# A change to a kernel

A Trainium2 kernel in Tile. Each change is traced through the code before it is run; then its result is given, and at the end why.

## The inputs

From the reference program:

~~~python
D_MODEL = 2048
BATCH = 1
SEQ = 256
DEPTH = 1
MEM_LEN = 256
RMS_EPS = 1e-6
MLSTM_HEADS = 4
MLSTM_WIDTH = D_MODEL // 2
MLSTM_V_DIM = MLSTM_WIDTH // MLSTM_HEADS
MLSTM_QK_DIM = MLSTM_V_DIM // 2
MLSTM_QK_WIDTH = MLSTM_HEADS * MLSTM_QK_DIM
MLSTM_CHUNK = 64
GATE_SOFTCAP = 15.0
RWKV_WIDTH = D_MODEL // 2
RWKV_HEAD = 64
RWKV_HEADS = RWKV_WIDTH // RWKV_HEAD
RWKV_DECAY_RANK = 64
RWKV_A_RANK = 64
RWKV_GATE_RANK = 160
RWKV_GN_EPS = 64e-5
MLSTM_COLS = (MLSTM_QK_WIDTH, MLSTM_QK_WIDTH, MLSTM_WIDTH, MLSTM_WIDTH, MLSTM_HEADS, MLSTM_HEADS)
RWKV_COLS = (RWKV_WIDTH, RWKV_WIDTH, RWKV_WIDTH, RWKV_DECAY_RANK, RWKV_A_RANK, RWKV_GATE_RANK)
MLSTM_TOTAL = sum(MLSTM_COLS)
RWKV_TOTAL = sum(RWKV_COLS)
GATE_TOTAL = 2 * D_MODEL
IN_COLS = MLSTM_TOTAL + RWKV_TOTAL + GATE_TOTAL
XATTN_HEADS = 4
XATTN_HEAD_DIM = 128
XATTN_WIDTH = XATTN_HEADS * XATTN_HEAD_DIM
D_FF = 4 * D_MODEL
CONV_WIDTH = 3
kernel_name = "hybrid_mlstm_rwkv7_gated_xattn_convffn"
~~~

The reference program's inputs, by name, type and shape:

~~~text
x: float32 [1, 256, 2048]
mem: float32 [1, 256, 2048]
mix_pre_norm: float32 [1, 2048]
w_in: float32 [1, 2048, 10536]
mlstm_b_i: float32 [1, 4]
mlstm_b_f: float32 [1, 4]
mlstm_head_norm: float32 [1, 1024]
rwkv_mu: float32 [1, 3360]
rwkv_w0: float32 [1, 1024]
rwkv_w_up: float32 [1, 64, 1024]
rwkv_a0: float32 [1, 1024]
rwkv_a_up: float32 [1, 64, 1024]
rwkv_g_up: float32 [1, 160, 1024]
rwkv_k_k: float32 [1, 1024]
rwkv_k_a: float32 [1, 1024]
rwkv_r_k: float32 [1, 16, 64]
rwkv_ln_g: float32 [1, 1024]
rwkv_ln_b: float32 [1, 1024]
w_branch_a: float32 [1, 1024, 2048]
w_branch_b: float32 [1, 1024, 2048]
w_mix_out: float32 [1, 2048, 2048]
mix_post_norm: float32 [1, 2048]
xattn_pre_norm: float32 [1, 2048]
mem_norm: float32 [1, 2048]
xattn_wq: float32 [1, 2048, 512]
xattn_wkv: float32 [1, 2048, 1024]
xattn_wo: float32 [1, 512, 2048]
xattn_post_norm: float32 [1, 2048]
ffn_pre_norm: float32 [1, 2048]
ffn_w_up: float32 [1, 2048, 16384]
ffn_conv_w: float32 [1, 3, 16384]
ffn_conv_b: float32 [1, 16384]
ffn_w_down: float32 [1, 8192, 2048]
ffn_post_norm: float32 [1, 2048]
~~~

## The kernel

This version passes the check below. Parts that the changes do not touch are left out, as marked.

~~~python
import math
from contextlib import ExitStack
import numpy as np
import concourse.bass as bass
import concourse.tile as tile
from concourse import mybir
F32 = mybir.dt.float32
F32R = mybir.dt.float32r
AF = mybir.ActivationFunctionType
ALU = mybir.AluOpType
AX = mybir.AxisListType
P = 128
D = 2048
S = 256
KD = D // P
EPS = 1e-6
GN_EPS = 64e-5
CAP = 15.0
DECAY = -math.exp(-0.5)
DFF = 8192
_COLS = [
    ("mixg", 16), ("xg", 16), ("mg", 16), ("fg", 16), ("hn", 8), ("mu", 27),
# ... lines 23 to 25 left out
PC = {}
# ... lines 27 to 30 left out
NPAR = _o
_CC = [("id", 128), ("sm", 64), ("im", 64), ("bd", 64)]
CC = {}
# ... lines 34 to 37 left out
NCON = _o
class Meter:
    def __init__(self, eng, fixed, per):
        self.eng, self.fixed, self.per, self.spent = eng, fixed, per, 0.0
    def __getattr__(self, name):
        f = getattr(self.eng, name)
        if name == "dma_start":
            return f
        def call(out, *a, **k):
            n = 1
            for w in out.shape[1:]:
                n *= w
            self.spent += self.fixed + self.per * n
            return f(out, *a, **k)
        return call
class Spread:
    RATE_D, RATE_A, CAP, DEBT = 790.0, 820.0, 1200.0, -700.0
    def __init__(self, act, dve):
        self.act, self.dve = act, dve
        self.bulk, self.back, self.chains = [], [], []
        self.cd = self.ca = 0.0
        self.tick = 0
    def _piece(self, s):
        d0, a0 = self.dve.spent, self.act.spent
        try:
            next(s["gen"])
        except StopIteration:
            s["done"] = True
        self.cd -= self.dve.spent - d0
        self.ca -= self.act.spent - a0
        if s["done"]:
            for l in (self.bulk, self.back, self.chains):
                if s in l:
                    l.remove(s)
    def add(self, gen, chain=0, phase=0, back=False, ahead_of=None):
        s = {"gen": gen, "done": False, "gap": chain, "next": self.tick + phase}
        if ahead_of in self.back:
            self.back.insert(self.back.index(ahead_of), s)
        else:
            (self.chains if chain else self.back if back else self.bulk).append(s)
        return s
    def own(self, gen):
        return {"gen": gen, "done": False}
    def half(self, front=False):
        self.tick += 1
        self.front = front
        self.cd = min(max(self.cd, self.DEBT) + self.RATE_D, self.CAP)
        self.ca = min(max(self.ca, self.DEBT) + self.RATE_A, self.CAP)
        for s in self.bulk[:1] + self.back[:2]:
            if self.cd > 0 and self.ca > 0 and not s["done"]:
                had = self.cd, self.ca
                self._piece(s)
                if (self.cd, self.ca) != had:
                    break
        for s in list(self.chains):
            if self.tick >= s["next"] and self.cd > -700 and self.ca > -700:
                self._piece(s)
                s["next"] = self.tick + s["gap"]
    def until(self, s, ready):
        while not ready():
            self._piece(s)
    def patience(self, s, n):
        for _ in range(n):
            if s["done"]:
                break
            yield
        self.need(s)
    def need(self, s):
        while s and not s["done"]:
            if s in self.bulk:
                self._piece(self.bulk[0])
            elif s in self.back:
                self._piece(self.back[0])
            else:
                self._piece(s)
def layer(tc, d, dbg=None):
    with ExitStack() as ctx:
        ctx.enter_context(tc.manual_schedule())
        _layer(ctx, tc, tc.nc, d, dbg or (lambda n, t: None))
def _layer(ctx, tc, nc, d, dbg):
    act, dve = Meter(nc.scalar, 200.0, 0.83), Meter(nc.vector, 130.0, 1.04)
    pool, pe, sp = nc.gpsimd, nc.tensor, nc.sync
    side = Spread(act, dve)
    cp = ctx.enter_context(tc.tile_pool(name="cp", bufs=1))
    wp = ctx.enter_context(tc.tile_pool(name="wp", bufs=4))
    mp = ctx.enter_context(tc.tile_pool(name="mp", bufs=1))
    pp = ctx.enter_context(tc.tile_pool(name="pp", bufs=4, space=bass.MemoryType.PSUM))
    def U(name, shape=None, dt=F32):
        return mp.tile(shape or [P, 8, S], dt, tag="U", bufs=7, name=name)
    def T2(name, shape=None, dt=F32):
        return mp.tile(shape or [P, 2, S], dt, tag="T2", bufs=6, name=name)
    def big(name, shape=None, dt=F32):
        return mp.tile(shape or [P, KD, S], dt, tag="big", bufs=2, name=name)
    def hT(name):
        return mp.tile([P, 2, KD, S], F32R, tag="hT", bufs=1, name=name)
    def C(name, tag, shape=None, dt=F32):
        return mp.tile(shape or [P, S], dt, tag=tag, bufs=1, name=name)
    def small(name, shape, bufs=2):
        return mp.tile(shape, F32, tag="sm_" + name, bufs=bufs, name=name)
    def acc(name, shape=None):
        return pp.tile(shape or [P, 512], F32, tag="acc", bufs=4, name=name)
    def aux(name, shape=None):
        return pp.tile(shape or [P, 512], F32, tag="aux", bufs=4, name=name)
    def mm(out, lhsT, rhs, start=True, stop=True):
        pe.matmul(out, lhsT, rhs, start=start, stop=stop, skip_group_check=True)
    def keep_warm(n):
        q = aux("warm", [P, P])
        for _ in range(n):
            mm(q, ones.broadcast_to((P, P)), ones.broadcast_to((P, P)))
    x0 = [U("x0"), U("x1")]
    xq = [x0[c // 4][:, c % 4 * 2:c % 4 * 2 + 2] for c in range(8)]
    par = cp.tile([P, NPAR], F32, name="par")
    act.dma_start(par[:, 0:16], d["par"][:, 0:16])
    act.dma_start(par[:, 16:NPAR], d["par"][:, 16:NPAR])
    con = cp.tile([P, NCON], F32, name="con")
    up = C("up", "bg0", [P, 1024])
    def pcol(n, i=0, w=1):
        return par[:, PC[n] + i:PC[n] + i + w]
    def ccol(n, w, o=0):
        return con[:, CC[n] + o:CC[n] + o + w]
    ident = ccol("id", 128)
    E2 = [slice(0, 64), slice(64, 128)]
    mhalf = cp.tile([P, 16], F32, name="mhalf")
    pool.memset(mhalf, -0.5)
    act.activation(mhalf[:, 0:1], mhalf[:, 0:1], AF.Copy)
    epsc = mhalf[:, 15:16]
    pool.memset(epsc, EPS)
    ones = cp.tile([P, 1], F32, name="ones")
    pool.memset(ones, 1.0)
    bones = cp.tile([P, P], F32R, name="bones")
    bf = C("bf", "ysb0", [P, P])
    pool.memset(bf, 0.0)
    for e in range(2):
        pool.memset(bf[E2[e], e * 64:e * 64 + 64], 1.0)
    pool.tensor_copy(bones, bf)
    seg = C("seg", "m1")
    pool.memset(seg, 1.0)
    pool.memset(seg[:, 0:S:64], 0.0)
    om = cp.tile([P, 27], F32, name="om")
    oka = cp.tile([P, 8], F32, name="oka")
    def rstd_of(out, ss, n, eps=EPS):
        v = small("var", [P, 8])[:, 0:out.shape[1]]
        dve.tensor_scalar(v, ss, 1.0 / n, eps, op0=ALU.mult, op1=ALU.add)
        pool.tensor_tensor(out, v, mhalf[:, 0:out.shape[1]], op=ALU.pow)
    def tables(name):
        nc.scalar.preload_act_table_set(name)
        act.spent += 1280.0
    def split(hi, lo, src):
        act.copy(hi, src)
        dve.tensor_sub(lo, src, hi)
    def split_gain(hi, lo, src, g):
        act.activation(hi, src, AF.Identity, scale=g)
        dve.scalar_tensor_tensor(lo, src, g, hi, op0=ALU.mult, op1=ALU.subtract)
    def halves(ap):
        return ap.rearrange("p k (b a) -> p k a b" if len(ap.shape) == 3 else "p (b a) -> p a b", a=2)
    def apart(ap):
        return ap.rearrange("p k (a b) -> p k a b" if len(ap.shape) == 3 else "p (a b) -> p a b", a=2)
    def turns(ap):
        return ap.rearrange("p (a b) -> p b a", a=2)
    def xsplit(hi, lo, src):
        split(apart(hi), apart(lo), halves(src))
    def xsplit_gain(hi, lo, src, g):
        split_gain(apart(hi), apart(lo), halves(src), g)
    def times(out, ps, row):
        if len(ps.shape) == 3:
            row = bc(row, ps.shape[1])
        dve.tensor_mul(apart(out), halves(ps), apart(row))
    def bc(ap, n):
        return ap.unsqueeze(1).broadcast_to((ap.shape[0], n, ap.shape[1]))
    class Stat:
        def __init__(self, name, tag="ysb1", sq="au"):
            self.name, self.tag, self.sq = name, tag, sq
            self.rc = cp.tile([P, 2], F32, name=name + "_c")
            self.n = 0
            self.done = False
        def start(self):
            self.acc = C(self.name, self.tag, [P, 2, S])
        def square(self):
            return C("sq", f"{self.sq}{self.n % 2}", [P, 2, S])
        def add(self, src):
            if self.n == 0:
                self.start()
                act.activation(self.acc, src, AF.Square)
            else:
                q = self.square()
                act.activation(q, src, AF.Square)
                dve.tensor_add(self.acc, self.acc, q)
            self.n += 1
        def fold(self):
            dve.tensor_add(self.acc[:, 0], self.acc[:, 0], self.acc[:, 1])
            self.parts = [self.acc[:, 0]]
        def last(self, src, tag, meanwhile):
            q, sq = aux("st", [P, S]), C("sql", tag, [P, 2, S])
            every = ones.broadcast_to((P, P))
            mm(q, every, self.parts[0], stop=False)
            for j in range(2):
                act.activation(sq[:, j], src[:, j], AF.Square)
                mm(q, every, sq[:, j], start=False, stop=j == 1)
            meanwhile()
            self.root(q)
            self.done = True
        def root(self, q):
            self.rb = cp.tile([P, S], F32, tag="strb", bufs=1, name=self.name + "_b")
            act.activation(self.rb, q, AF.Ln, scale=1.0 / D, bias=epsc)
            act.activation(self.rb, self.rb, AF.Exp, scale=-0.5)
        def column(self):
            q = aux("st", [P, 2])
            for i, v in enumerate(self.parts):
                for t in range(2):
                    mm(q[:, t:t + 1], v[:, t * P:(t + 1) * P], ones, start=(i == 0 and t == 0),
                       stop=(i == len(self.parts) - 1))
            rstd_of(self.rc, q, D)
            self.done = True
        def rows(self, n, m):
            self.fold()
            for _ in range(n):
                yield
            while not side.front:
                yield
            q = aux("st", [P, S])
            mm(q, ones.broadcast_to((P, P)), self.parts[0])
            self.root(q)
            for _ in range(m):
                yield
            self.done = True
        def row(self):
            q = aux("stb", [P, S])
            for t in range(2):
                mm(q[:, t * P:(t + 1) * P], self.rc[:, t:t + 1].broadcast_to((P, P)), ident)
            return q
        def column_of_sums(self, n=1, m=1, front=False):
            self.fold()
            for _ in range(n):
                yield
            while front and not side.front:
                yield
            self.column()
            self.done = False
            for _ in range(m):
                yield
            self.done = True
        def finish(self, n=2):
            yield from self.column_of_sums(n - 1, n, True)
            self.rb = cp.tile([P, S], F32, tag="strb", bufs=1, name=self.name + "_b")
            dve.tensor_copy(self.rb, self.row())
            yield
    blocks = []
    def block(kind, srcs, xs, evac, before=None, cols=512, pool_=None, pre=None, bankwise=False, tail=0,
              two=False, wide=None):
        blocks.append(dict(kind=kind, srcs=srcs, xs=xs, evac=evac, before=before, cols=cols,
                           pool=pool_ or acc, pre=pre, task=None, bankwise=bankwise, tail=tail, two=two, wide=wide is not None, xw=wide))
        return blocks[-1]
    class Feed:
        def __init__(self):
            self.src = [s for b in blocks for s in b["srcs"]]
            self.raw, self.st, self.nd, self.ns, self.nl = {}, {}, 0, 0, 0
            self.sm = wsm
        def dma(self, upto):
            while self.nd <= min(upto, len(self.src) - 1):
                s = self.src[self.nd]
                if self.nd < 8:
                    r = self.sm[self.nd // 4][:, self.nd % 4]
                else:
                    r = wp.tile(list(s.shape), F32, tag="raw", bufs=3, name="raw")
                sp.dma_start(r, s)
                self.raw[self.nd] = r
                self.nd += 1
        def staged(self, name, r):
            w = wp.tile([P, 1024], F32R, tag=name, bufs=5, name=name)
            k, c = r.shape[1:]
            return w[:, 0:k * c].rearrange("p (k c) -> p k c", k=k)
        def hi(self, upto):
            while self.ns <= min(upto, len(self.src) - 1):
                self.dma(self.ns)
                r = self.raw[self.ns]
                wh = self.staged("wh", r)
                nc.scalar.copy(wh, r)
                self.st[self.ns] = [wh, None]
                self.ns += 1
        def first(self):
            r, wh, wl = self.raw.pop(0), self.staged("wh", self.src[0]), self.staged("wl", self.src[0])
            nc.vector.tensor_copy(wh[:, 0], r[:, 0])
            for kj in range(2):
                x_split(0, kj)
                if kj:
                    nc.scalar.copy(wh[:, 1], r[:, 1])
                nc.vector.tensor_sub(wl[:, kj], r[:, kj], wh[:, kj])
            self.st[0] = [wh, wl]
            self.ns = self.nl = 1
        def lo(self, upto):
            self.hi(upto)
            while self.nl <= min(upto, len(self.src) - 1):
                r = self.raw.pop(self.nl)
                wl = self.staged("wl", r)
                nc.vector.tensor_sub(wl, r, self.st[self.nl][0])
                self.st[self.nl][1] = wl
                self.nl += 1
    def tm_products(o, t, c, wx, first, last):
        wh, wl, xh, xl = wx
        t = slice(t // P * P, t // P * P + P)
        wh, wl = (w[:, c:c + 512].rearrange("p (a b) -> p b a", a=2) for w in (wh, wl))
        mm(o, xh[:, t], wh, start=first, stop=False)
        mm(o, xl[:, t], wh, start=False, stop=False)
        mm(o, xh[:, t], wl, start=False, stop=last)
    def run():
# ... lines 343 to 348 left out
        for b in blocks:
# ... lines 350 to 356 left out
            elif b["kind"] == "fm":
                banks = [b["pool"]("fm", [P, 2, S]) for _ in range((nm + 1) // 2 * (1 + b["two"]))]
            else:
                banks = [b["pool"]("tm") for _ in range(2 * (b["cols"] // 512))]
            nk = sum(s.shape[1] for s in b["srcs"]) // (1 + b["two"])
            k = 0
            nt = len(b["srcs"]) if b["bankwise"] else b["tail"]
            if nt:
                b["srcs"], tail = b["srcs"][:-nt], b["srcs"][-nt:]
            for ci, s in enumerate(b["srcs"]):
                second = b["two"] and ci % 2
                if second:
                    k -= s.shape[1]
                if b["pre"]:
                    b["pre"](ci, feed)
                feed.lo(i + 1)
                side.half(True)
                side.more = lambda: feed.hi(i + 2)
                ahead = b["xs"](k)
                feed.lo(i + 3)
                feed.dma(i + 6)
                wh, wl = feed.st.pop(i)
                for kj in range(s.shape[1]):
                    xh, xl = b["xs"](k) if kj else ahead
                    first, last = k == 0, k == nk - 1
                    if b["wide"]:
# ... lines 383 to 387 left out
                    elif b["kind"] == "fm":
                        xh, xl = turns(xh), turns(xl)
                        for m in range(nm):
                            o = banks[second * 2 + m // 2][:, m % 2]
                            a, c = (w[:, kj, m * P:(m + 1) * P] for w in (wh, wl))
                            mm(o, a, xh, start=(first and m % 2 == 0), stop=False)
                            if not (b["two"] and ci == 0 and first):
                                mm(o, a, xl, start=False, stop=False)
                            mm(o, c, xh, start=False, stop=last)
                        if b["two"] and ci == 0 and first:
                            for m in range(nm):
                                mm(banks[m // 2][:, m % 2], wh[:, kj, m * P:(m + 1) * P], xl, start=False, stop=False)
                    else:
                        for g, o in enumerate(banks):
                            tm_products(o, g * P * 512 // b["cols"], g * 512 % b["cols"], (wh[:, kj], wl[:, kj], xh, xl),
                                        first, last)
                            if len(banks) == 4 and g == 1:
                                side.half()
                    k += 1
                    if kj + 1 < s.shape[1] and (not b["wide"] or kj % 2):
                        side.half()
                i += 1
            if nt:
                feed.lo(i + nt - 1)
                steps = []
                for s in tail:
                    w = feed.st.pop(i)
                    for kj in range(s.shape[1]):
                        steps.append((w, kj) + tuple(b["xs"](k)))
                        k += 1
                    i += 1
                for g, o in enumerate(banks):
                    for si, (w, kj, xh, xl) in enumerate(steps):
                        if b["kind"] == "tm":
                            tm_products(o, g * P * 512 // b["cols"], g * 512 % b["cols"], (w[0][:, kj], w[1][:, kj], xh, xl),
                                        False, si == len(steps) - 1)
                        for m in range(2 if b["kind"] == "fm" else 0):
                            a, c = (v[:, kj, (g * 2 + m) * P:(g * 2 + m + 1) * P] for v in w)
                            mm(o[:, m], a, turns(xh), start=(b["bankwise"] and si == 0 and m == 0), stop=False)
                            mm(o[:, m], a, turns(xl), start=False, stop=False)
                            mm(o[:, m], c, turns(xh), start=False, stop=si == len(steps) - 1)
# ... lines 429 to 435 left out
    def W(name, blk):
        return [d[name][blk, c] for c in range(d[name].shape[1])]
# ... lines 438 to 440 left out
    xs0 = lambda k: (hh[:, k], hl[:, k])
    st0 = Stat("st0")
    def x_split(c, j):
        split_gain(hh[:, c * 2 + j], hl[:, c * 2 + j], xq[c][:, j], pcol("mixg", c * 2 + j))
    def x_piece(c):
        for j in range(2):
            x_split(c, j)
    def x_load(c):
        sp.dma_start(xq[c], d["x"][:, c * 2:c * 2 + 2])
    def pre_sm(ci, feed):
# ... lines 451 to 456 left out
        if ci + 3 < 8:
            x_piece(ci + 3)
        else:
            for c in range((ci - 5) * 2, (ci - 5) * 2 + 2):
                st0.add(xq[c])
        if ci == 4:
            sp.dma_start(con, d["con"])
    def pre_r0(ci, feed):
        if ci == 0:
            sp.dma_start(up[0:64], d["w_up"])
        if ci == 1:
            sp.dma_start(up[64:128], d["a_up"])
    M, tasks = {}, {}
    flip = [0]
    def PR():
        flip[0] += 1
        if flip[0] % 2:
            M["pr"] = C("pr", "bg1", [P, 2, 2, S])
        return M["pr"][:, 1 - flip[0] % 2]
    def shiftmix(out, pr, mi, rows=slice(0, P)):
        act.activation(out[rows], pr[rows], AF.Copy, scale=om[rows, mi:mi + 1])
        dve.scalar_tensor_tensor(out[rows, 1:S], pr[rows, 0:S - 1], pcol("mu", mi)[rows], out[rows, 1:S],
                                 op0=ALU.mult, op1=ALU.add)
    def sm_evac(ps):
        dve.tensor_scalar(om, pcol("mu", 0, 27), -1.0, 1.0, op0=ALU.mult, op1=ALU.add)
        dve.tensor_scalar(oka, pcol("ka", 0, 8), -1.0, 1.0, op0=ALU.mult, op1=ALU.add)
        for c in (6, 7):
            st0.add(xq[c])
            yield
        yield from st0.finish(3)
        pr = PR()
        times(pr, ps[0], st0.rb)
        wa, gl = C("wa", "m0"), T2("gl")
        gl0, gl1 = gl[:, 0], gl[:, 1]
# ... lines 491 to 493 left out
        pr = PR()
        times(pr[:, 0], ps[1][:, 0], st0.rb)
        shiftmix(gl1, pr[:, 0], 26, slice(0, 32))
        R = [T2("rows") for _ in range(4)]
        M["rows"] = R
        tasks["gates"] = side.add(gates(), chain=1)
        act.copy(R[0][0:4, 0], pr[32:36, 0])
        act.copy(R[0][0:4, 1], pr[64:68, 0])
        act.activation(wa[0:64], wa[0:64], AF.Tanh)
        tasks["smr"] = side.add(sm_rest(wa, gl0, gl1), back=True)
        yield
    def sm_rest(wa, gl0, gl1):
# ... lines 506 to 538 left out
    cols = cp.tile([P, 8, 4], F32, name="cols")
    enm = cp.tile([P, 2, 4], F32, name="enm")
    IS, YQ, YF = 6, 2, 2
    CI = {(0, 0): 0, (0, 1): 1, (0, 2): 2, (0, 3): 3, (1, 2): 4, (1, 3): 5}
    id4 = cp.tile([4, 4], F32R, name="id4")
    def gates():
        act.copy(id4, con[0:4, 0:4])
        RT = M["rows"]
        R = [RT[i // 2][0:4, i % 2] for i in range(8)]
# ... lines 548 to 568 left out
        bl = b4[:, :, 63]
        wsum = small("wsum", [4, 6, 4], bufs=1)
        mpv = small("mpv", [4, 4], bufs=1)
        csr = {1: R4[2], 2: R4[3], 3: fr}
        def as_they_are(dq):
            for c in range(dq, 2 * (dq // 2) + 2):
                pool.tensor_copy(csr[dq][:, c], cl4[:, c])
# ... lines 576 to 639 left out
    pce = cp.tile([P, 8, 4], F32, name="pce")
    def r_evac(hf):
        def gen(ps):
            if hf == 0:
                M["rr"] = U("rr")
            for g in range(2):
                pr = PR()
                times(pr, ps[g], st0.rb)
                yield
                for j in range(2):
                    p = hf * 4 + g * 2 + j
                    shiftmix(M["rr"][:, p], pr[:, j], p)
                yield
        return gen
    def k_evac(hf):
        def gen(ps):
# ... lines 656 to 659 left out
            for g in range(2):
                pr = PR()
                times(pr, ps[g], st0.rb)
                yield
                for j in range(2):
# ... lines 665 to 667 left out
            for g in range(2):
                tasks["k"] = side.add(k_group(hf * 4 + g * 2), back=True)
            if hf == 1:
                tasks["inv"] = side.add(inverses(), back=True)
        return gen
    def k_group(p0):
        yield from side.patience(tasks["smr"], 60)
        KR, BK, at, lw, rr = M["KR"], M["BK"], M["at"], M["lw"], M["rr"]
        ss = slice(p0, p0 + 2)
        yield from side.patience(tasks["gates"], 60)
        if p0 == 0:
            tables("natural_log_exp_and_others")
        if p0 % 4:
            kt = U("kt", [P, 4, 2, S])
            k2, kk, nr, ep = (kt[:, i] for i in range(4))
        else:
            kt = [C("kt", f"au{i}", [P, 2, 2, S]) for i in range(2)]
            k2, kk, nr, ep = (kt[i // 2][:, i % 2] for i in range(4))
        kr = BK.rearrange("p a c s t -> p a (c s t)")[:, ss, 0:S]
# ... lines 687 to 693 left out
        act.activation(nr, kk, AF.Square)
        q = yield from head_sums("ssk", nr)
        dve.tensor_scalar(nr, q, 1e-24, None, op0=ALU.max)
        act.activation(ep, cum, AF.Exp, scale=DECAY)
# ... lines 698 to 721 left out
    def head_sums(name, v):
        h, l = T2("hsh", dt=F32R), T2("hsl", dt=F32R)
        yield
        split(h, l, v)
        for _ in range(6):
            yield
        q = aux(name, [P, 2, S])
        for j in range(2):
            mm(q[:, j], bones, h[:, j], stop=False)
            mm(q[:, j], bones, l[:, j], start=False)
        return q
    def inverses():
        yield from side.patience(tasks["k"], 60)
        KR, BK = M["KR"], M["BK"]
        flat = lambda v: v.rearrange("p a b -> p (a b)")
        L = C("L", "au0", [P, 32, 32])
# ... lines 738 to 753 left out
        A = C("A", "au1", [P, 32, 32])
# ... lines 755 to 772 left out
        dve.transpose(flat(M["cmt"][:, 1]), flat(Lt))
        M["inv"] = True
        start_rwkv()
        yield
    def start_rwkv():
        if M.get("inv") and ("v", 0) in M and ("v", 1) in M and 0 not in tasks:
            tasks[0] = tasks[1] = side.add(together([rwkv(0), rwkv(1)]), chain=3, phase=4)
    def together(gens):
        while gens:
            for g in list(gens):
                try:
                    next(g)
                except StopIteration:
                    gens.remove(g)
            yield
    def v_evac(hf):
        def gen(ps):
            if hf == 0:
                M["vT"], M["vt"] = U("vT"), U("vt", [P, 2, 1024])
            for g in range(2):
                p0 = hf * 4 + g * 2
                pr = PR()
                times(pr, ps[g], st0.rb)
                yield
                for j in range(2):
# ... lines 798 to 801 left out
            for t in range(2):
# ... lines 803 to 806 left out
                yield
            M["v", hf] = True
            start_rwkv()
            tasks["bon", hf] = side.add(bonus(hf), back=True)
        return gen
    def bonus(hf):
        yield from side.patience(tasks["k"], 60)
        M["bv"] = M["vT"]
        for g in range(2):
            p0 = hf * 4 + g * 2
            q = yield from head_sums("bon", M["rr"][:, p0:p0 + 2])
            dve.tensor_mul(M["bv"][:, p0:p0 + 2], q, M["vT"][:, p0:p0 + 2])
            yield
    T = [cp.tile([P, 4, 64], F32, name=f"T{hf}") for hf in range(2)]
    def rwkv(hf):
        KR, BK = M["KR"], M["BK"]
# ... lines 823 to 826 left out
        def heads():
            for j in range(4):
                for e in range(2):
                    yield j, e
        ysb = None
        for c in range(4):
# ... lines 833 to 837 left out
            if c < 3:
# ... lines 839 to 842 left out
                yield
            au = C("au", f"au{hf}", [P, 2, 2, 4, 64])
            ab, uv = au[:, 0], au[:, 1]
            qs = [aux("gram", [P, 4, 128]) for _ in range(2)]
            for j, e in heads():
# ... lines 848 to 904 left out
            if c < 3:
                pcb = pce[:, p0:p0 + 4, c].unsqueeze(2).broadcast_to((P, 4, 64))
                if c:
                    dve.tensor_add(T[hf], T[hf], q2)
                    dve.tensor_mul(T[hf], T[hf], pcb)
                else:
                    dve.tensor_mul(T[hf], q2, pcb)
            yield
# ... lines 913 to 924 left out
            bg = C("bg", f"bg{hf}", [P, 2, 512])
            sq = bg[:, 0].rearrange("p (a b) -> p a b", a=8)
            act.activation(sq, y, AF.Square)
            var = small("gv", [P, 8])
            dve.tensor_reduce(var, sq, axis=AX.X, op=ALU.add)
            r = small("gr", [P, 8])
            rstd_of(r, var, 64, GN_EPS)
# ... lines 932 to 944 left out
            yield
        M["r", hf] = True
        if ("r", 1 - hf) in M:
            tasks["hb"] = side.add(hb_split(), back=True)
    def q_evac(i):
        def gen(ps):
            if i == 0:
                yield from side.patience(tasks["k"], 12)
                M["qk"] = U("qk")
            qk = M["qk"]
            for g in range(2):
                o = qk[:, i * 4 + g * 2:i * 4 + g * 2 + 2]
                times(o, ps[g], st0.rb)
                yield
            if i == 1:
# ... lines 960 to 970 left out
    def vm_evac(n):
        def gen(ps):
            if n == 0:
                M["vm"] = U("vm", [P, 2, 1024])
            for t in range(2):
                act.activation(M["vm"][:, t, n * 512:(n + 1) * 512], ps[t], AF.Copy, scale=st0.rc[:, t:t + 1])
            yield
        return gen
    def o_evac(n):
        def gen(ps):
            if n == 0:
                side.need(tasks["bon", 1])
                M["so"] = U("so", [P, 2, 1024])
            for t in range(2):
                act.activation(M["so"][:, t, n * 512:(n + 1) * 512], ps[t], AF.Sigmoid, scale=st0.rc[:, t:t + 1])
            yield
            if n == 1:
                yield from mlstm()
        return gen
    def mlstm():
# ... lines 991 to 994 left out
        for t in range(2):
            js = [0] if t == 0 else [0, 1]
            qd = aux("den", [P, 4])
            pws = pw[:, :, 0:128]
# ... lines 999 to 1040 left out
    def hb_split():
        side.need(o1["task"])
        gl0, gl1 = M["gl"]
        gup = [C("gup", f"au{i}", [P, 2, 512]) for i in range(2)]
        for i, w in enumerate(gup):
            pool.dma_start(w[:, 0], d["g_up"][0:128, i * 512:i * 512 + 512])
# ... lines 1047 to 1056 left out
        for p2 in range(4):
            if p2 % 2 == 0:
                w = gup[p2 // 2]
                wh, wl = C("gwh", "bg0", [P, 2, 512], F32R), C("gwl", "bg1", [P, 512], F32R)
                split(wh[:, 0], wl, w[:, 0])
                act.copy(wh[0:32, 1], w[0:32, 1])
# ... lines 1063 to 1074 left out
            dve.tensor_mul(M["bv"][:, s2], M["bv"][:, s2], q)
            split(hb[0][:, s2], hb[1][:, s2], M["bv"][:, s2])
            yield
    def gate_evac(i, cb):
        def gen(ps):
            sg = M["sg", i, cb] = [T2("sg", [P, 512]) for _ in range(2)]
            for t in range(2):
                act.activation(sg[t], ps[t], AF.Sigmoid, scale=st0.rc[:, t:t + 1])
                yield
        return gen
    def br_evac(i, cb):
        def gen(ps):
            sg = M["sg", i, cb]
            if cb == 0 and i == 0:
                M["pa"] = [U("pa0", [P, D]), U("pa1", [P, D])]
            if cb == 0 and i == 1:
                M["mg"] = [big("mgh", dt=F32R), big("mgl", dt=F32R)]
            for t in range(2):
                pa = M["pa"][t][:, cb * 512:cb * 512 + 512]
                if i == 0:
                    dve.tensor_mul(pa, ps[t], sg[t])
                else:
                    dve.tensor_mul(sg[t], ps[t], sg[t])
                    dve.tensor_add(sg[t], sg[t], pa)
                yield
            if i == 0:
                return
            yield
            for t in range(2):
                q = aux("mT", [P, 4, P])
                for j in range(4):
                    pe.transpose(q[:, j], sg[t][:, j * P:(j + 1) * P], ident)
                mg = [apart(M["mg"][j][:, cb * 4:cb * 4 + 4])[:, :, :, t * 64:t * 64 + 64] for j in range(2)]
                split(mg[0], mg[1], halves(q))
                yield
        return gen
    def y_evac(b, st, key, gname):
        def gen(ps):
            if b == 0:
                M[key] = [U("z0"), U("z1")]
            z = M[key][b // 2]
            def carry(g, j):
                m = (b % 2) * 4 + g * 2 + j
                act.activation(z[:, m], ps[g][:, j], AF.Copy, scale=pcol(gname, b * 4 + g * 2 + j))
            late = b == 3 and key == "z2"
            if late:
                st.add(ps[0])
                st.fold()
                for j in range(2):
                    carry(0, j)
                st.last(ps[1], "bg0", lambda: carry(1, 0))
                carry(1, 1)
                yield
                return
            for g in range(2):
                st.add(ps[g])
                for j in range(2):
                    carry(g, j)
                yield
            if b == 3:
                yield from st.column_of_sums()
        return gen
    def part(v, k2):
        return v[k2 // 4][:, (k2 % 4) * 2:(k2 % 4) * 2 + 2]
    class Residual:
        def __init__(self, st, key, st2, hi, lo, gname, early):
            self.a = (st, key, hi, lo, gname)
            self.early, self.stats = early, None
            self.st2, self.ready = st2, 0
            if early:
                self.task = side.add(self.run(), chain=1)
            else:
                self.task = side.own(self.run())
        def run(self):
            st, key, hi, lo, gname = self.a
            z, xr = M[key], M["xr"]
            for _ in range(10):
                if st.done:
                    break
                yield
            while not st.done:
                side._piece(side.bulk[0])
            if self.early:
                rb = st.row()
            else:
                rb = st.rb
                keep_warm(7)
            def parts(i, js=(0, 1)):
                for j in js:
                    k = i * 2 + j
                    act.activation(apart(hi[:, k]), halves(part(xr, i)[:, j]), AF.Identity, scale=pcol(gname, k))
                for j in js:
                    k = i * 2 + j
                    dve.scalar_tensor_tensor(apart(lo[:, k]), halves(part(xr, i)[:, j]), pcol(gname, k), apart(hi[:, k]),
                                             op0=ALU.mult, op1=ALU.subtract)
                self.ready = i + 1
            def scale(i):
                dve.tensor_mul(part(z, i), part(z, i), bc(rb, 2))
            def add(i):
                dve.tensor_add(part(xr, i), part(xr, i), part(z, i))
            if self.early:
                self.task["gap"] = 2
                yield
            a, x = part(z, 0), part(xr, 0)
            for j in range(2):
                dve.tensor_mul(a[:, j], a[:, j], rb)
                dve.tensor_add(x[:, j], x[:, j], a[:, j])
            parts(0)
            scale(1)
            yield
            for i in range(1, 8):
                if i == 1:
                    add(1)
                if i < 7:
                    scale(i + 1)
                    add(i + 1)
                parts(i)
                if i == 1 and not self.early:
                    side.more()
                if i == 6:
                    self.stats = side.add(self.squares(), chain=1)
                yield
        def squares(self):
            for i in range(8):
                self.st2.add(part(M["xr"], i))
                if i < 7:
                    yield
            yield from self.st2.rows(6 if self.early else 2, 1)
        def wait(self, n):
            for _ in range(n):
                if self.stats and self.stats["done"]:
                    break
                yield
            side.need(self.task)
            side.need(self.stats)
        def tile(self, k):
            n = min(k // 2 + (3 if self.early else 2), 8)
            side.until(self.task, lambda: self.ready >= n)
            return self.a[2][:, k], self.a[3][:, k]
    block("fm", [d["w_sm"][c] for c in range(8)], xs0, sm_evac, cols=384, pre=pre_sm)
    for hf in range(2):
        block("fm", W("w_in", hf), xs0, r_evac(hf), pre=pre_r0 if hf == 0 else None)
    for hf in range(2):
        block("fm", W("w_in", 2 + hf), xs0, k_evac(hf))
    for hf in range(2):
        block("fm", W("w_in", 4 + hf), xs0, v_evac(hf))
    def drain_bulk():
        while side.bulk:
            side._piece(side.bulk[0])
    block("fm", W("w_in", 6), xs0, q_evac(0))
    block("fm", W("w_in", 7), xs0, q_evac(1), )
    for n in range(2):
        block("tm", W("w_in", 8 + n), xs0, vm_evac(n))
    for n in range(2):
        o1 = block("tm", W("w_in", 10 + n), xs0, o_evac(n))
    def need_hb():
        for hf in range(2):
            side.need(tasks[hf])
        side.need(tasks["hb"])
    sty = Stat("sty")
    stm = Stat("stm", "ysb0")
    def mem_prep():
        mx = hT("mx")
        M["mh"], M["ml"] = mx[:, 0], mx[:, 1]
        ts = []
        for c in range(10):
            if c % 2 == 0 and c < 8:
                ts.append(C("mem", f"bg{c // 2 % 2}", [P, 4, S]))
                sp.dma_start(ts[c // 2], d["mem"][:, c * 2:c * 2 + 4])
            if c >= 2:
                t = ts[c // 2 - 1][:, c % 2 * 2:c % 2 * 2 + 2]
                for j in range(2):
                    k = c * 2 - 4 + j
                    split_gain(M["mh"][:, k], M["ml"][:, k], t[:, j], pcol("mg", k))
                stm.add(t)
            yield
        yield from stm.finish()
    def start_mem():
        tasks["mem"] = side.add(mem_prep(), chain=3)
    def gated(i, cb, before):
        xs = lambda k: (M[("ha", "hb")[i]][0][:, k], M[("ha", "hb")[i]][1][:, k])
        return block("tm", W("w_br", i * 4 + cb), xs, br_evac(i, cb), before=before)
    AHEAD = 2
    for i in range(2):
        for cb in range(4 + AHEAD):
            if cb >= AHEAD:
                before = None
                if cb == AHEAD:
                    before = need_hb if i else lambda: side.need(o1["task"])
                br = gated(i, cb - AHEAD, before)
            if cb < 4:
                block("tm", W("w_in", 12 + i * 4 + cb), xs0, gate_evac(i, cb))
    br["before"] = start_mem
    def load_x():
        tables("natural_log_exp_and_others")
        M["xr"] = [U("xr0"), U("xr1")]
        for i in range(2):
            sp.dma_start(M["xr"][i], d["x"][:, i * 8:i * 8 + 8])
    def mo_xs(k):
        if k == 12:
            side.need(br["task"])
        return M["mg"][0][:, k], M["mg"][1][:, k]
    for b in range(4):
        block("fm", W("w_mo", b), mo_xs, y_evac(b, sty, "z1", "postg"),
              before=load_x if b == 1 else None)
    stx = Stat("stx")
    mxs = lambda k: (M["mh"][:, k], M["ml"][:, k])
    def start_res1():
        side.need(tasks["mem"])
        M["qh"] = big("qh", dt=F32R), big("ql", dt=F32R)
        M["res"] = Residual(sty, "z1", stx, M["qh"][0], M["qh"][1], "xg", True)
    def kx_evac(ps):
        M["kT"] = [T2("kT") for _ in range(2)]
        for g in range(2):
            times(M["kT"][g], ps[g], stm.rb)
        yield
    def qx_evac(ps):
        yield from M["res"].wait(16)
        while not side.front:
            yield
        M["qT"] = [T2("qT") for _ in range(2)]
        for g in range(2):
            dve.tensor_mul(M["qT"][g], ps[g], bc(stx.rb, 2))
        for _ in range(2):
            yield
        tasks["sm"] = side.add(stagger([softmax(h) for h in range(4)]), chain=1)
    def vx_evac(ps):
        xv = C("xv", "bg0", [P, 2, 512])
        M["xv"] = [xv[:, t] for t in range(2)]
        for t in range(2):
            act.activation(M["xv"][t], ps[t], AF.Copy, scale=stm.rc[:, t:t + 1])
        yield
    def stagger(gens):
        live, left = [], list(gens)
        while live or left:
            if left and side.front:
                live.append(left.pop(0))
            for g in list(live):
                try:
                    next(g)
                except StopIteration:
                    live.remove(g)
            yield
    def softmax(h):
# ... lines 1319 to 1327 left out
        if h == 0:
            M["spr"] = C("spr", "bg1", [P, 2, 2, S])
        pr = M["spr"][:, h % 2]
        ps_ = small("psum", [P, 2])
# ... lines 1332 to 1343 left out
        if h % 2 == 0:
            M["pTs", h // 2] = C("pT", f"au{h // 2}", [P, 2, 2, S])
        M["pT", h] = M["pTs", h // 2][:, h % 2]
        yield
        act.copy(M["pT", h], q)
        yield
    def xo():
        M["oT"] = U("oT", [P, 2, 4, S], F32R)
        for h2 in range(2):
            q = aux("xo", [P, 2, S])
            for j in range(2):
                h = h2 * 2 + j
                for mt in range(2):
                    mm(q[:, j], M["xv"][mt][:, h * P:(h + 1) * P], M["pT", h][:, mt], start=(mt == 0), stop=(mt == 1))
            xsplit(M["oT"][:, 0, h2 * 2:h2 * 2 + 2], M["oT"][:, 1, h2 * 2:h2 * 2 + 2], q)
            yield
    block("fm", W("w_xk", 0), mxs, kx_evac, before=start_res1)
    block("fm", W("w_xq", 0), lambda k: M["res"].tile(k), qx_evac)
    xv = block("tm", W("w_xv", 0), mxs, vx_evac)
    st3 = Stat("st3")
    def need_o():
        side.need(tasks["sm"])
        side.need(xv["task"])
        side.need(side.add(xo()))
    for b in range(4):
        xo3 = block("fm", W("w_xo", b), lambda k: (M["oT"][:, 0, k], M["oT"][:, 1, k]), y_evac(b, st3, "z2", "xpostg"),
              before=need_o if b == 0 else None, bankwise=b == 3)
    stf = Stat("stf")
    def start_ffn():
        side.RATE_D = 650.0
        M["cv"] = C("cv", "ysb0", [P, 4, P])
        act.dma_start(M["cv"], d["conv"])
        side.need(xo3["task"])
        M["fx"] = hT("fx")
        M["res"] = Residual(st3, "z2", stf, M["fx"][:, 0], M["fx"][:, 1], "fg", False)
    M["ac"] = []
    def actile(k):
        while len(M["ac"]) <= (k // 16 if k < 32 else 2 + (k - 32) // 8):
            n = len(M["ac"])
            M["ac"].append(big("ac") if n < 2 else U("ac"))
        return M["ac"][k // 16][:, k % 16] if k < 32 else M["ac"][2 + (k - 32) // 8][:, (k - 32) % 8]
    def fu_evac(b):
        def gen(ps):
# ... lines 1387 to 1389 left out
            def base(i):
                for j in range(2):
                    f = i * 64 + b * 2 + j
                    act.activation(tt[i][j], us[i][:, j], AF.Identity, scale=cv[:, 2, f:f + 1], bias=cv[:, 3, f:f + 1])
            def taps(i):
                for j in range(2):
                    f = i * 64 + b * 2 + j
                    o, u = tt[i][j], us[i][:, j]
                    dve.scalar_tensor_tensor(o[:, 1:S], u[:, 0:S - 1], cv[:, 1, f:f + 1], o[:, 1:S],
                                             op0=ALU.mult, op1=ALU.add)
                    dve.scalar_tensor_tensor(o[:, 2:S], u[:, 0:S - 2], cv[:, 0, f:f + 1], o[:, 2:S],
                                             op0=ALU.mult, op1=ALU.add)
            if b == 0:
                yield from M["res"].wait(30)
                side.add(x_tokens(), chain=6, phase=40)
            dve.tensor_mul(us[0], ps[0], bc(stf.rb, 2))
            yield
            base(0)
            dve.tensor_mul(us[1], ps[1], bc(stf.rb, 2))
            yield
            base(1)
# ... lines 1411 to 1420 left out
    def fw_evac(f):
        def gen(ps):
# ... lines 1423 to 1426 left out
            for i in range(2):
                dve.tensor_add(us[:, i], ps[i][:, 0], lo[:, i])
            dve.tensor_mul(us, us, bc(stf.rb, 2))
            yield
            tt = [C(n, f"{t}{f % 2}") for n, t in (("tg", "m"), ("tu", "mt"))]
# ... lines 1432 to 1444 left out
    def fu_xs(f):
        def xs(k):
            if f == 63 and k == 8:
                asplit(0)
                asplit(2)
            return M["res"].tile(k)
        return xs
    def fu_evac2(ps):
        for b in range(2):
            yield from fu_evac(b)(ps[b * 2:b * 2 + 2])
    block("fm", [w for c in zip(W("w_fu", 0), W("w_fu", 1)) for w in c], fu_xs(0), fu_evac2, before=start_ffn, two=True)
    block("fm", W("w_fu", 2), fu_xs(2), fu_evac(2), pool_=aux)
    for f in range(6, 64):
        fu = block("fm", W("w_fw", f - 6), fu_xs(f), fw_evac(f), cols=256, wide=lambda k: M["fx"][:, :, k])
    M["as"] = {}
    def asplit(k):
        if k not in M["as"]:
            n = k // 2
            a = mp.tile([P, 1024], F32R, tag=f"au{n % 2}", bufs=1, name="as")
            a = a.rearrange("p (i j s) -> p i j s", i=2, j=2)
            a, b_ = a[:, 0], a[:, 1]
            for j in range(2):
                split(a[:, j], b_[:, j], actile((k + j) % 64))
                M["as"][k + j] = (a[:, j], b_[:, j])
        return M["as"][k]
    def ax(n):
        def xs(k):
            kk = n * 64 + k
            if kk == 58:
                side.need(fu["task"])
            if kk == 24:
                load_gain()
            if k % 2 == 0:
                asplit(kk)
                if kk + 2 < 128 and (k < 62 or n == 0):
                    asplit(kk + 2)
            return M["as"].pop(kk)
        return xs
    def x_tokens():
        M["xt"] = []
        for f in range(4):
            if f % 2 == 0:
                M["xt"].append(U("xt", [P, 2, 1024]))
            q = C("xq", f"au{f % 2}", [P, 4, 2, 4, 32])
            flat = q.rearrange("p k t b i -> p (k t b i)")
            for i in range(2):
# ... lines 1491 to 1499 left out
    def load_gain():
        end = mp.tile([P, 2, 2, 1024], F32, tag="hT", bufs=1, name="end")
        M["gain"], M["z3", 1] = end[:, 0].rearrange("p t c -> p (t c)"), end[:, 1]
        sp.dma_start(M["gain"], d["fpg"].partition_broadcast(P))
    ssq = small("ssq", [P, 2, 4], bufs=1)
    rco = small("rco", [P, 2], bufs=1)
    def fd_evac(n):
        def gen(ps):
# ... lines 1508 to 1510 left out
            def squares(g):
                jk = T2("jk", [P, 512])
                act.activation(jk, ps[g], AF.Square, accum_out=ssq[:, g // 2, n * 2 + g % 2:n * 2 + g % 2 + 1])
            def gain(g):
                c = slice(g % 2 * 512, g % 2 * 512 + 512)
                dve.tensor_mul(z[:, g // 2, c], ps[g], M["gain"][:, n * 1024 + c.start:n * 1024 + c.stop])
            def finish(t):
                ss = small("sso", [P, 1], bufs=2)
                dve.tensor_reduce(ss, ssq[:, t], axis=AX.X, op=ALU.add)
                rstd_of(rco[:, t:t + 1], ss, D)
            def result(t, c, eng, a=0, n=512):
                f = slice(c % 2 * 512 + a, c % 2 * 512 + a + n)
                x, z_ = M["xt"][c // 2][:, t, f], M["z3", c // 2][:, t, f]
                dve.scalar_tensor_tensor(x, z_, rco[:, t:t + 1], x, op0=ALU.mult, op1=ALU.add)
                eng.dma_start(d["out"][t, :, c * 512 + a:c * 512 + a + n], x)
# ... lines 1526 to 1552 left out
    for n in range(2):
        block("tm", W("w_fd", n), ax(n), fd_evac(n), cols=1024, pool_=acc if n else aux,
              tail=4 if n else 0)
    run()
    drain_bulk()
def _blocks(w, cols):
    k, n = w.shape
    kp = 1024 // cols
    return np.ascontiguousarray(w.reshape(k // (P * kp), kp, P, n // cols, cols).transpose(3, 0, 2, 1, 4))
def _pairs(w):
    return w.reshape(w.shape[0], -1, 256, 2).transpose(0, 1, 3, 2).reshape(w.shape)
def _ptile(v):
    return np.ascontiguousarray(v.reshape(-1, P).T)
def constants():
    con = np.zeros((P, NCON), np.float32)
    i = np.arange(P)
    con[:, CC["id"]:CC["id"] + 128] = np.eye(P)
    j = np.arange(64)
    con[:, CC["sm"]:CC["sm"] + 64] = (i % 64)[:, None] < j[None]
    con[:, CC["im"]:CC["im"] + 64] = (i % 64)[:, None] <= j[None]
    con[:, CC["bd"]:CC["bd"] + 64] = (i % 64)[:, None] // 32 == j[None] // 32
    return con
def prepare(i):
# ... lines 1576 to 1580 left out
    par = np.zeros((P, NPAR), np.float32)
    def put(n, v, rows=P):
        par[:rows, PC[n]:PC[n] + v.shape[1]] = v
    put("postg", _ptile(f["mix_post_norm"][0]))
    put("xpostg", _ptile(f["xattn_post_norm"][0]))
# ... lines 1586 to 1625 left out
def kernel(**inputs):
    import concourse.bacc as bacc
    from concourse.bass_utils import run_bass_kernel_spmd
    arrays = {f"in_{k}_dram": np.ascontiguousarray(v) for k, v in prepare(inputs).items()}
    nc = bacc.Bacc("TRN2", target_bir_lowering=False, num_devices=1, dynamic_dma_scratch_size=8192)
    d = {k[3:-5]: nc.dram_tensor(k, v.shape, mybir.dt.from_np(v.dtype), kind="ExternalInput").ap()
         for k, v in arrays.items()}
    d["out"] = nc.dram_tensor("out_0_dram", (2, P, D), F32, kind="ExternalOutput").ap()
    with tile.TileContext(nc) as tc:
        layer(tc, d)
    r = run_bass_kernel_spmd(nc, [arrays], core_ids=[0])
    return np.asarray(r.results[0]["out_0_dram"]).reshape(1, S, D)
~~~

## The check

Each version is built for the chip and then run in the instruction-level simulator with its race detector on. The run must end, and the outputs must be finite and agree with the reference within bounds. A version can fail by a data race, a semaphore race, a deadlock, NaN or inf, wrong values, a read of memory that it has not written, or a refusal by the build. The simulator fills memory that was never written with NaN and refuses most reads of bytes that still belong to an earlier tile. Tile gives a tile its slot at its first write; tiles of one tag take their slots in the order in which the code first writes them, while other ready work may be reordered; a deadlock over slots is found when the kernel is built. The race detector takes semaphore waits and drains, with what follows from them, as order. Queue order serves between TensorE's matmuls and transposes, except in the row-tile case below; on another engine it does not order a compute instruction's write after an earlier compute instruction's read, whatever the distance. It also counts as data races, when nothing orders them, two engines on one PSUM bank and 32-partition quadrant, reads included; two matmuls from different row tiles of one tiling mode into one bank and quadrant; and two Pool instructions in which different Q7 cores both read or both write the same 16 partitions, the cores being counted from each operand's start partition. A wait on an engine's compute instruction covers its earlier compute instructions. Most reads of SBUF or PSUM bytes last written under another tensor's name are refused, padding included.

## Change 1, to the kernel above

~~~diff
--- before.py
+++ after.py
@@ -205,8 +205,8 @@
     def bc(ap, n):
         return ap.unsqueeze(1).broadcast_to((ap.shape[0], n, ap.shape[1]))
     class Stat:
-        def __init__(self, name, tag="ysb1", sq="au"):
-            self.name, self.tag, self.sq = name, tag, sq
+        def __init__(self, name, tag="ysb1", sq="au", home=None):
+            self.name, self.tag, self.sq, self.home = name, tag, sq, home
             self.rc = cp.tile([P, 2], F32, name=name + "_c")
             self.n = 0
             self.done = False
@@ -237,7 +237,8 @@
             self.root(q)
             self.done = True
         def root(self, q):
-            self.rb = cp.tile([P, S], F32, tag="strb", bufs=1, name=self.name + "_b")
+            self.rb = C(self.name + "_b", self.home, [P, S]) if self.home else \
+                cp.tile([P, S], F32, tag="strb", bufs=1, name=self.name + "_b")
             act.activation(self.rb, q, AF.Ln, scale=1.0 / D, bias=epsc)
             act.activation(self.rb, self.rb, AF.Exp, scale=-0.5)
         def column(self):
@@ -248,11 +249,11 @@
                        stop=(i == len(self.parts) - 1))
             rstd_of(self.rc, q, D)
             self.done = True
-        def rows(self, n, m):
+        def rows(self, n, m, front=True):
             self.fold()
             for _ in range(n):
                 yield
-            while not side.front:
+            while front and not side.front:
                 yield
             q = aux("st", [P, S])
             mm(q, ones.broadcast_to((P, P)), self.parts[0])
@@ -1132,7 +1133,7 @@
                     carry(g, j)
                 yield
             if b == 3:
-                yield from st.column_of_sums()
+                yield from st.rows(1, 0, False)
         return gen
     def part(v, k2):
         return v[k2 // 4][:, (k2 % 4) * 2:(k2 % 4) * 2 + 2]
@@ -1154,10 +1155,8 @@
                 yield
             while not st.done:
                 side._piece(side.bulk[0])
-            if self.early:
-                rb = st.row()
-            else:
-                rb = st.rb
+            rb = st.rb
+            if not self.early:
                 keep_warm(7)
             def parts(i, js=(0, 1)):
                 for j in js:
@@ -1231,7 +1230,7 @@
         for hf in range(2):
             side.need(tasks[hf])
         side.need(tasks["hb"])
-    sty = Stat("sty")
+    sty = Stat("sty", home="bg1")
     stm = Stat("stm", "ysb0")
     def mem_prep():
         mx = hT("mx")
~~~

### Trace

1. The diff in order.
   - `Stat.__init__` gains `home=None`, stored on the object.
   - `root`: `self.rb` comes from `C(name + "_b", home, [P, S])` (pool `mp`, bufs 1) when `home` is set, else from the old `strb` slot of `cp`.
   - `rows` gains `front=True`; with False its wait for `side.front` is skipped.
   - `y_evac`, b == 3: `column_of_sums()` becomes `rows(1, 0, False)`. PSUM `aux` tile `st` grows from [P, 2] to [P, 256].
   - `Residual.run`: early takes `st.rb` instead of the PSUM tile from `st.row()`; `keep_warm(7)` remains for the non-early one.
   - `sty = Stat("sty", home="bg1")`: the tag is `bg1`.

2. Which statistics reach the changed code? `y_evac` is called with `sty`/"z1" and `st3`/"z2". For "z2" at b == 3, `late` is true and `return` comes before the new line. So `rows(1, 0, False)` runs for `sty` alone. `stx` and `stf` still call `rows(6 or 2, 1)` with front True, as before. Only `sty` has a home, so `st0`, `stm`, `stx`, `st3` and `stf` keep `strb`.

3. Why not `strb`, and does anything collide there? `stm.finish` writes `stm.rb` in `strb`, and `kx_evac` reads it in the block after `w_mo`. `sty.rb` in `strb` would have needed that slot while it is live; `bg1` avoids this. `stx.rb` follows `stm.rb` in `strb` as it did.

4. Run the new generator by hand. At b = 3, g = 0 and g = 1 each do `st.add(ps[g])` and carries, then yield. By then `n` is 8, with the accumulator in `ysb1`. `rows`: `self.fold()` adds half 1 into half 0 and sets `parts`; the single `yield` passes; the `front` loop is skipped; `q` is taken; one matmul writes it; `root(q)` emits Ln and Exp; the m = 0 loop is empty; `done = True`; the generator ends. The yield at the end of `column_of_sums` is gone, so `done` comes one piece earlier.

5. Could the reader take `st.rb` before it exists? `run` loops up to ten yields on `st.done`, then `while not st.done: side._piece(side.bulk[0])`. `done` is set only after `root` has bound `self.rb` and emitted both activations. In the forced loop the last `_piece` meets StopIteration and leaves `bulk`, but the condition is re-tested before `bulk[0]` is indexed. The new path has no wait for `side.front`, which matters because that loop never calls `half`; a front wait there could spin. The False argument closes it.

6. Matmul legality. `mm(q, ones.broadcast_to((P, P)), self.parts[0])`: stationary [128, 128] F32 with step 0, moving [128, 256] F32, output 256 fp32 columns = 1,024 bytes, inside one 2 KiB bank. `start` defaults to True, so, as the Trainium skill's PSUM page says of `first_mm`, the bits are cleared over the bank and the product overwrites. Every element of `q` is written before Ln reads it. The sum over 128 partitions of squares that cover 16 row groups gives the sum over D = 2048 at each column, replicated on all partitions.

7. Values. Old: `rstd_of(rc, q, D)` is (ss/D + 1e-6)^(-0.5), spread through an identity matmul. New: Ln(ss/D + epsc), then Exp(-0.5 · that), the same quantity, with `epsc` = `mhalf[:, 15:16]` set to EPS. Token order: the `w_mo` products use `turns(xh)`, and `turns` splits the stored axis as (a b) and emits (b a), which undoes the order in which `br_evac` stores `mg`, so PSUM columns are in natural token order, as `z` and `xr` are. The old column form indexed tokens 0..127 and 128..255 of the same accumulator, so the new row index agrees. Precision: the ScalarE page gives up to 165 ULP for exp, about 2e-5 relative at most, and this is the form that already scales z2. Is it within the check's bounds? The bounds are not printed, but z1 is the same kind of operand.

8. Activation table. Does a set holding Ln and Exp stand active? `load_x`, before block b = 1, calls `tables("natural_log_exp_and_others")`; the skill's ScalarE page names that set as holding both. After it, printed ScalarE work up to `root` is Square, Copy and Identity. Sigmoid comes from `gate_evac`, and those `sg` tiles feed `br_evac`, whose last task is needed at `mo_xs(12)`. Even `mo` block 0 reaches k = 12, so all sigmoids are emitted before block 1. No switch intervenes.

9. Now slot `bg1`. Earlier owners: `pr` (`PR`), `kt`-era work, rwkv's `bg1`, `gwl` in `hb_split`, then `mem` tiles with c = 2 and c = 6. `need_hb` forces `hb_split` before the i = 1 branch products, and `start_mem` runs before the last of these. `mem_prep` with chain 3 makes 10 pieces, about 30 ticks, plus a few for `finish`; the last branch block and four `w_mo` blocks offer about 16 halves each. Its `bg1` reads end at c = 9. `start_res1` also needs `tasks["mem"]`; where the omitted `run` lines place an evacuation relative to the next `before` is not printed, but the tick count alone puts the reads long before `sty.root`.

10. Next owner of `bg1`: `spr`, in `softmax`, added by `qx_evac` after `M["res"].wait(16)`. That calls `side.need(self.task)`, so `scale(7)`, the last reader of `rb` (emitted at i = 6), precedes the first write of `spr` in program order. Does anything between take `bg1`? `kx_evac` uses `T2`; `vx_evac` uses `bg0`; `xo` uses U and aux; `squares` uses au. None. Thus the release of `sty_b` does not depend on an instruction queued behind `spr`, and no cycle forms.

11. The accumulator in `ysb1`: `stx.start` takes that slot in `squares`, added at i == 6 of `run`, after the matmul that reads `sty.parts[0]`. The release follows in order.

12. PSUM `aux`, 4 slots: the removed `stb` was held by DVE until `scale(7)`; now `st` is released after Ln. Fewer live banks at every point, so no new slot wait arises. PE write against ACT read of the bank is a tile dependency, with semaphores made by Tile.

13. Operands of the readers: `dve.tensor_mul(a[:, j], a[:, j], rb)` has [P, 256] on both; `bc(rb, 2)` gives [P, 2, 256] with step 0. Both start at partition 0 in SBUF, so the quadrant rule of the VectorE page is kept. ACT writes and DVE reads are tied through the tile; no Pool instruction is involved.

14. Removed writes: `sty.rc` is now never written. Who reads it? `Stat.row` for `sty` has no caller left, and `vx_evac`/`gate_evac` use `stm.rc` and `st0.rc`. An untouched tile harms nothing. Space: `bg1` already holds [P, 2, 2, S] tiles, 4,096 bytes, against 1,024 for `sty_b`.

15. Weighing: no fault followed. The riskiest access is `sty_b` in `bg1` between `mem` and `spr`; `side.need(self.task)` in `Residual.wait` closes the late side and the finished `mem_prep` the early side. What remains is the unseen part of `run` and the bound on values. The forecast is a pass.

Verdict before the run: it passes the check (chance of passing: 89 in 100).

### Result

The version passed the check. It also gave the right result on a Trainium2 chip.

## Why change 1 passed

A near version deadlocked:

~~~text
DeadlockException: Deadlock detected!
Tile sty_b_7719 (needed by I-7720, InstActivation from kernel.py::51) is waiting for a slot of tag 'strb' of pool 'cp' (bufs=1); all of that tag's slots are held by stm_b_7187.
Tile raw_7738 (needed by I-7739, InstDMACopy from kernel.py::302) is waiting for a slot of tag 'raw' (without tag= or offset=, a tile's tag is its name) of pool 'wp' (bufs=3); all of that tag's slots are held by raw_7628, raw_7667, raw_7703.
If the tiles on a line above must be live at the same time, raise bufs= for their tag or give some of them another tag.
  line 1632, in kernel: with tile.TileContext(nc) as tc:
~~~

From that version to this one:

~~~diff
--- before.py
+++ after.py
@@ -206,6 +206,6 @@
         return ap.unsqueeze(1).broadcast_to((ap.shape[0], n, ap.shape[1]))
     class Stat:
-        def __init__(self, name, tag="ysb1", sq="au"):
-            self.name, self.tag, self.sq = name, tag, sq
+        def __init__(self, name, tag="ysb1", sq="au", home=None):
+            self.name, self.tag, self.sq, self.home = name, tag, sq, home
             self.rc = cp.tile([P, 2], F32, name=name + "_c")
             self.n = 0
@@ -238,5 +238,6 @@
             self.done = True
         def root(self, q):
-            self.rb = cp.tile([P, S], F32, tag="strb", bufs=1, name=self.name + "_b")
+            self.rb = C(self.name + "_b", self.home, [P, S]) if self.home else \
+                cp.tile([P, S], F32, tag="strb", bufs=1, name=self.name + "_b")
             act.activation(self.rb, q, AF.Ln, scale=1.0 / D, bias=epsc)
             act.activation(self.rb, self.rb, AF.Exp, scale=-0.5)
@@ -1230,5 +1231,5 @@
             side.need(tasks[hf])
         side.need(tasks["hb"])
-    sty = Stat("sty")
+    sty = Stat("sty", home="bg1")
     stm = Stat("stm", "ysb0")
     def mem_prep():
~~~

The easiest place to break is the slot of `sty.rb`. `stm.finish` puts `stm.rb` in `strb`, one slot, and `kx_evac` reads it only in the block after `w_mo`; `sty.root` runs inside the last `w_mo` evacuation, before that read. The message shows the near version doing this: `sty_b_7719`, needed by activation I-7720, waits for `strb`, held by `stm_b_7187`.

The second line, I-7739 waiting for a `raw` slot, fits likely this: the held raws await `nc.scalar.copy(wh, r)`, queued behind I-7720 on ScalarE, so the weights of the `kx` block, and with them the last read of `stm_b`, never come. The message does not name those copies.

`sty = Stat("sty", home="bg1")`, with the branch in `root`, takes `sty_b` out of that tag. In `bg1` the earlier printed users are past: the last `mem` read is at c = 9 of `mem_prep`. The next user, `spr`, is created in `softmax`, added only after `M["res"].wait(16)` calls `side.need(self.task)`, hence after `scale(7)`, the last read of `rb`. The deciding rule is the message's: a one-slot tag cannot hold two tiles that must live together.

The trace in hindsight. The forecast was right. Step 3 decided it: `stm.rb` is live across `sty.root`; step 10 closed the far side of `bg1`. It did not foresee the ScalarE queue part of the cycle. False: step 12, "Fewer live banks at every point": `st` takes one bank in both forms; only the later `stb` bank is saved. Step 7, "up to 165 ULP": that maximum is for [1,2); the ScalarE page computes 187 over [-10,10], about 2.2e-5. Step 9, "`kt`-era work", is unsupported: the printed `kt` tiles sit in `au0`/`au1` or `U`. Step 9, "about 16 halves each", is false for the last branch block: its `hb` is split from `bv`, which has eight row groups, so that block offers about 8; with the four `w_mo` blocks the total is still about 72, ample for `mem_prep`. Step 9 left the omitted part of `run` open, and steps 7 and 15 the unprinted bounds; the pass settles both for this version, and the chip run its values.

To carry over. When a statistic gains a tile in a one-slot tag, check whether the tag's present tile still has a reader later in the code, and whether that read depends on work queued behind the new tile's first write.
